# A change to a kernel

A Trainium2 kernel in Tile. Each change is traced through the code before it is run; then its result is given, and at the end why.

## The inputs

From the reference program:

~~~python
D_MODEL = 1024
BATCH = 1
SEQ = 2048
DEPTH = 1
DEC_BATCH = 8
DEC_SEQ = 8
PAST_LEN = 16384
PAGE_SIZE = 128
N_MIXERS = 4
NH = 4
GROUP_WIDTH = D_MODEL // N_MIXERS
HEAD_DIM = GROUP_WIDTH // NH
MIX_WIDTH = N_MIXERS * GROUP_WIDTH
D_FF = 4 * D_MODEL
EPS = 1e-6
RWKV_R_W = 32
RWKV_R_A = 32
RWKV_R_G = 64
RWKV_GN_EPS = 64e-5
GLA_R = 16
GLA_CHUNK = 16
GLA_GATE_NORM = 16.0
DN_CONV = 4
DN_CHUNK = 64
SSM_STATE = 128
SSM_GROUPS = 2
SSM_CONV = 4
SSM_CHUNK = 64
SSM_XBC = GROUP_WIDTH + 2 * SSM_GROUPS * SSM_STATE
RWKV_SIZES = (GROUP_WIDTH, GROUP_WIDTH, GROUP_WIDTH, RWKV_R_W, RWKV_R_A, RWKV_R_G)
GLA_SIZES = (GROUP_WIDTH, GROUP_WIDTH, GROUP_WIDTH, GROUP_WIDTH, GLA_R)
DN_SIZES = (3 * GROUP_WIDTH, GROUP_WIDTH, NH, NH)
SSM_SIZES = (GROUP_WIDTH, SSM_XBC, NH)
RWKV_COLS = sum(RWKV_SIZES)
GLA_COLS = sum(GLA_SIZES)
DN_COLS = sum(DN_SIZES)
SSM_COLS = sum(SSM_SIZES)
IN_SIZES = (RWKV_COLS, GLA_COLS, DN_COLS, SSM_COLS)
P_TOTAL = sum(IN_SIZES)
F32 = jnp.float32
~~~

The reference program's inputs, by name, type and shape:

~~~text
x_prompt: float32 [1, 2048, 1024]
x_sample: float32 [8, 8, 1024]
state_rwkv_shift: float32 [1, 8, 896]
state_rwkv_wkv: float32 [1, 8, 4, 64, 64]
state_gla: float32 [1, 8, 4, 64, 64]
state_dn_conv: float32 [1, 8, 3, 768]
state_dn: float32 [1, 8, 4, 64, 64]
state_ssm_conv: float32 [1, 8, 3, 768]
state_ssm: float32 [1, 8, 4, 64, 128]
c_prompt: float32 [1, 1024]
c_sample: float32 [8, 1024]
ada_w: float32 [1, 1024, 6144]
ada_b: float32 [1, 6144]
norm1_w: float32 [1, 1024]
norm2_w: float32 [1, 1024]
w_in: float32 [1, 1024, 3996]
w_out: float32 [1, 1024, 1024]
w_up: float32 [1, 1024, 4096]
w_down: float32 [1, 4096, 1024]
rwkv_mu: float32 [1, 896]
rwkv_w0: float32 [1, 256]
rwkv_w2: float32 [1, 32, 256]
rwkv_a0: float32 [1, 256]
rwkv_a2: float32 [1, 32, 256]
rwkv_g2: float32 [1, 64, 256]
rwkv_k_k: float32 [1, 256]
rwkv_k_a: float32 [1, 256]
rwkv_r_k: float32 [1, 256]
rwkv_ln_w: float32 [1, 256]
rwkv_ln_b: float32 [1, 256]
gla_gk_w2: float32 [1, 16, 256]
gla_gk_b: float32 [1, 256]
gla_norm_w: float32 [1, 256]
dn_conv_w: float32 [1, 4, 768]
dn_A_log: float32 [1, 4]
dn_dt_bias: float32 [1, 4]
dn_norm_w: float32 [1, 256]
ssm_conv_w: float32 [1, 4, 768]
ssm_conv_b: float32 [1, 768]
ssm_dt_bias: float32 [1, 4]
ssm_A_log: float32 [1, 4]
ssm_D: float32 [1, 4]
ssm_norm_w: float32 [1, 256]
final_norm_w: float32 [1024]
~~~

## The kernel

This version passes the check below. Parts that the changes do not touch are left out, as marked.

~~~python
import math
from contextlib import ExitStack
import numpy as np
import concourse.bass as bass
import concourse.tile as tile
from concourse import mybir
F32 = mybir.dt.float32
F32R = mybir.dt.float32r
U8 = mybir.dt.uint8
AF = mybir.ActivationFunctionType
ALU = mybir.AluOpType
AX = mybir.AxisListType
D = 1024
KT = 8
T_P = 2048
T_S = 64
NT = T_P + T_S
# ... lines 18 to 21 left out
F_BLOCKS = [[(0, 352)], [(352, 360)], [(712, 350), (1062, 350)], [(1412, 350), (1762, 350)]]
AW = 360
AUX_T = 2
WR, WH, WL = 4, 3, 3
A_SLOTS = [[("a0", "a1") if (i > 0) == (q > 0) else ("a2", "a3") for q in range(len(p))] for i, p in enumerate(A_PASSES)]
PCOLS = {"ada_b": 0, "norm1": 48, "norm2": 56, "final": 64}
NPP = 72
class Dense:
    def __init__(self, es, tc, io):
        self.tc, self.nc, self.io = tc, tc.nc, io
        nc = self.nc
        self.const = es.enter_context(tc.tile_pool(name="const", bufs=1))
        self.wp = es.enter_context(tc.tile_pool(name="wpool", bufs=1))
        self.ps = es.enter_context(tc.tile_pool(name="dps", bufs=DPS, space=bass.MemoryType.PSUM))
        self.dram = es.enter_context(tc.tile_pool(name="dram", bufs=1, space=bass.MemoryType.DRAM))
        self.uid = self.lo_i = self.mod_i = 0
        self.held = self.aux = self.w_dma = self.xalloc = None
        self.a_rstd = {}
        nc.scalar.preload_act_table_set("exp_and_others")
        c = self.const
        self.ident = c.tile([128, 128], F32, name="ident")
        nc.sync.dma_start(self.ident, io["c_ident"])
        self.ones = c.tile([128, 128], F32, name="ones")
        nc.vector.memset(self.ones, 1.0)
        self.pp = c.tile([128, NPP], F32, name="pp")
        nc.sync.dma_start(self.pp, io["pp"])
        self.biases = {}
        self.x2 = self.dram.tile([128, KT, NT], F32, name="x2d")
# ... lines 50 to 64 left out
    def psum(self, tag="d"):
        if self.aux is None:
            return self.ps.tile([128, 512], F32, tag="d", name=self.n("psd"))
        pool, bufs = (self.ps, DPS) if tag == "d" else (self.aux, dict(t=AUX_T, e=5 - AUX_T)[tag])
        return pool.tile([128, 512], F32, tag=tag, name=self.n("ps" + tag), bufs=bufs)
    def d2(self, tag="d2", bufs=None):
        return self.sb.tile([128, self.W], F32, tag=tag, name=self.n(tag), bufs=bufs or self.temps)
    def act(self, tags, w, bufs=1):
        return [self.sb.tile([128, KT, w], F32R, tag=tag, name=self.n(tag), bufs=bufs) for tag in tags]
    def wload(self, src):
        nc, out = self.nc, []
        for h in range(2):
            raw = self.wp.tile([128, 512], F32, tag="wr", name=self.n("wr"), bufs=WR)
            hi = self.wp.tile([128, 512], F32R, tag="wh", name=self.n("wh"), bufs=WH)
            lo = self.wp.tile([128, 512], F32R, tag="wl", name=self.n("wl"), bufs=WL)
            self.w_dma = nc.sync.dma_start(raw, src[:, h * 512 : h * 512 + 512]).ins.name
            nc.scalar.copy(hi, raw)
            self.lo_i += 1
            self.lo_eng[self.lo_i % len(self.lo_eng)].tensor_tensor(out=lo, in0=raw, in1=hi.bitcast(F32), op=ALU.subtract)
# ... lines 84 to 88 left out
    def mm3(self, ps, w, ks, first=True, last=True, **kw):
        nc = self.nc
        whi, wlo = w
        for i, (xh, xl) in enumerate(ks):
# ... lines 93 to 103 left out
    def ada(self, raw, halves, psum, tmp):
        nc, c = self.nc, self.const
        self.ada_raw, self.ada_halves, self.ada_psum, self.ada_tiles = raw, halves, psum, []
        cT = tmp[:, 0:256].rearrange("p (k b) -> p k b", b=32)
# ... lines 108 to 110 left out
        sg = tmp[:, 256:328].rearrange("p (k b) -> p k b", b=9)
# ... lines 112 to 115 left out
        self.fold4 = tmp[:, 328:337]
# ... lines 117 to 125 left out
    def ada_part(self, i):
        nc = self.nc
        g, k = (1, 0, 2, 3, 4, 5)[i // 8], i % 8
        raw = self.ada_raw()
        for h in range(2):
            d = nc.sync.dma_start(raw[h], self.io["ada_w"][g, k][:, h * 512 : h * 512 + 512])
            if self.w_dma:
                self.after_w(d)
        self.ada_tiles.append(raw)
# ... lines 135 to 138 left out
        for k, w in enumerate(self.ada_tiles):
# ... lines 140 to 155 left out
    def rstd_bc(self, s, n):
# ... lines 157 to 159 left out
        blocks = [(j, min(bw, n - j * bw)) for j in range(nb)]
        ps = self.psum("t")
        c = self.sb.tile([128, 4], F32, tag="rsc", name=self.n("rsc"), bufs=2)
        for j, m in blocks:
# ... lines 164 to 170 left out
        for j, m in blocks:
            nc.tensor.matmul(ps[:, j * bw : j * bw + m], lhsT=c[:m, j : j + 1].to_broadcast([m, 128]),
                             rhs=self.ident[:m, :m], start=True, stop=True)
        r = self.d2("rstd", 2)
        nc.scalar.copy(r[:, :n], ps[:, :n])
        return r
    def pow(self, ap, ex, p0=0):
        e = self.bias(ex)[p0 : p0 + ap.shape[0]]
        self.nc.gpsimd.tensor_tensor(out=ap, in0=ap, in1=e.to_broadcast(list(ap.shape)), op=ALU.pow)
# ... lines 180 to 185 left out
    def sumsq(self, s, x, first):
# ... lines 187 to 189 left out
        else:
            q = self.d2()[:, : x.shape[1]]
# ... lines 192 to 197 left out
    def modulate(self, src, r, A, shb, t0, n, hi, lo):
        nc = self.nc
        ns = self.split_cols(t0, n)
        for k in range(KT):
            x = self.xload(src, k, t0, n)
            t = self.d2()
# ... lines 204 to 206 left out
            if self.mod_eng() is nc.gpsimd:
# ... lines 208 to 211 left out
                nc.scalar.activation(hi[:, k, ns:n], t[:, ns:n], AF.Identity, bias=sh)
                nc.vector.scalar_tensor_tensor(out=lo[:, k, ns:n], in0=t[:, ns:n], scalar=sh,
                                               in1=hi[:, k, ns:n].bitcast(F32), op0=ALU.add, op1=ALU.subtract)
            if ns:
                xs = x[:, :ns]
                nc.vector.tensor_tensor(out=xs, in0=xs, in1=r[:, :ns], op=ALU.mult)
                nc.vector.tensor_tensor(out=self.b8(xs), in0=self.b8(xs), in1=self.m8(A[:, k, 1:9]), op=ALU.mult)
                nc.vector.tensor_tensor(out=self.b8(xs), in0=self.b8(xs), in1=self.m8(self.mod[:, shb + k, 1:9]), op=ALU.add)
                nc.scalar.copy(hi[:, k, :ns], xs)
                nc.vector.tensor_tensor(out=lo[:, k, :ns], in0=xs, in1=hi[:, k, :ns].bitcast(F32), op=ALU.subtract)
    def hold(self, tile):
        self.held = []
        for k in range(KT):
            self.held.append(tile(k))
            self.xget(self.held[k], self.io["xT"], k, *A_PASSES[0][0])
    def xget(self, t, src, k, t0, n):
        self.nc.sync.dma_start(t[:, :n], src[:, k, t0 : t0 + n])
    def xload(self, src, k, t0, n):
        if t0 == 0 and self.held is not None:
            return self.held[k]
        t = self.d2("xp", self.xs) if self.xalloc is None else self.xalloc()
        self.xget(t, src, k, t0, n)
        return t
    def stage_A(self, i, store, between):
        nc = self.nc
        acts = []
        for q, (t0, n) in enumerate(A_PASSES[i]):
            hi, lo = self.act(A_SLOTS[i][q], n)
            if (t0, n) not in self.a_rstd:
                self.norm_A(t0, n)
            self.modulate(self.io["xT"], self.a_rstd[t0, n], self.A1, 0, t0, n, hi, lo)
            acts.append((t0, n, hi, lo))
            self.held = None
        for j, ct in enumerate([31] + list(range(31))):
            between(j)
            if i + 1 < len(A_PASSES) and j in (16, 22)[: len(A_PASSES[i + 1])]:
                self.norm_A(*A_PASSES[i + 1][j == 22])
            for (t0, n, _, _), ps in zip(acts, self.project(self.io["w_in"][ct], [(n, hi, lo) for _, n, hi, lo in acts])):
                o = self.d2("uo", 2)
                nc.scalar.copy(o[:, :n], ps)
                store(ct, t0, n, o)
    def norm_A(self, t0, n):
        s = self.d2("ssum", 2)
        for k in range(KT):
            self.sumsq(s[:, :n], self.xload(self.io["xT"], k, t0, n)[:, :n], k == 0)
        self.a_rstd[t0, n] = self.rstd_bc(s, n)
    def gated_add(self, dst, ps, base, ct, ns, n):
        nc = self.nc
        nc.vector.scalar_tensor_tensor(out=dst[:, ns:n], in0=ps[:, ns:n], scalar=self.mod[:, base + ct, 0:1], in1=dst[:, ns:n],
                                       op0=ALU.mult, op1=ALU.add)
        if ns:
# ... lines 263 to 273 stand in the diff
                    ps = self.psum("t")
                    for k in range(4):
                        if k % 2 == 0:
                            yc = yload(t0 + j, m, q * 2 + k // 2)
                        nc.tensor.transpose(ps[:, k * m : k * m + m], yc[:m, k % 2 * 128 : k % 2 * 128 + 128], self.ident[:m, :m])
                    p3 = ps[:, : 4 * m].rearrange("p (k m) -> p k m", m=m)
                    h = hi[:, q * 4 : q * 4 + 4, j : j + m]
                    nc.scalar.copy(h, p3)
                    nc.vector.tensor_tensor(out=lo[:, q * 4 : q * 4 + 4, j : j + m], in0=p3, in1=h.bitcast(F32), op=ALU.subtract)
            s = self.d2("ssum", 2)
            for ct in range(KT):
                ps, = self.project(self.io["w_out"][ct], [(n, hi, lo)], "e")
                x = self.xload(self.io["xT"], ct, t0, n)
                self.gated_add(x, ps, 16, ct, self.split_cols(t0, n), n)
                nc.sync.dma_start(self.x2[:, ct, t0 : t0 + n], x[:, :n])
                self.sumsq(s[:, :n], x[:, :n], ct == 0)
            rs.append((s, n))
        return rs
    def F_mod(self, bi, rs, htags, hbufs=1):
        hs = []
        for (t0, n), r in zip(F_BLOCKS[bi], [self.rstd_bc(s[:, :n], n) for s, n in rs]):
            hi, lo = self.act(htags, n, hbufs)
            self.modulate(self.x2, r, self.A2, 24, t0, n, hi, lo)
            hs.append((n, hi, lo))
        return hs
    def split(self, hi, lo, x):
        nc = self.nc
        nc.scalar.copy(hi, x)
        self.lo_i += 1
        self.lo_eng[self.lo_i % len(self.lo_eng)].tensor_tensor(out=lo, in0=x, in1=hi.bitcast(F32), op=ALU.subtract)
    def forms_x(self, bi, rs, slot):
        nc = self.nc
        (ta, n), (tb, _) = F_BLOCKS[bi]
        ra, rb = [self.rstd_bc(s[:, :n], n) for s, n in rs]
        out = [tuple(slot(2 * i + j).bitcast(F32R).rearrange("p (k n) -> p k n", k=4) for j in range(2)) for i in range(7)]
        for k in range(4):
            q = {}
            for name, kk, t0, r in (("11", k, ta, ra), ("12", k, tb, rb), ("22", k + 4, tb, rb), ("21", k + 4, ta, ra)):
                x = self.xload(self.x2, kk, t0, n)
                t = self.d2()[:, :n]
                nc.vector.scalar_tensor_tensor(out=t, in0=x[:, :n], scalar=self.A2[:, kk, 0:1], in1=r[:, :n], op0=ALU.mult, op1=ALU.mult)
                nc.scalar.activation(t, t, AF.Identity, bias=self.mod[:, 24 + kk, 0:1])
                q[name] = t
            sub = lambda a, b, eng: (lambda o: (eng.tensor_tensor(out=o, in0=a, in1=b, op=ALU.subtract), o)[1])(self.d2()[:, :n])
            put = lambda i, x: self.split(out[i][0][:, k], out[i][1][:, k], x)
            put(0, q["11"])
            t1 = sub(q["12"], q["11"], nc.vector)
            t2 = sub(q["22"], t1, nc.vector)
            put(1, t2)
            put(2, q["21"])
            put(3, sub(q["22"], q["12"], nc.gpsimd))
            put(4, t1)
            put(5, sub(q["21"], t2, nc.gpsimd))
            put(6, q["22"])
        return out
    def forms_w(self, srcs, wide):
        nc = self.nc
        raw = []
        for src in srcs:
            for h in range(2):
                t = self.wp.tile([128, 512], F32, tag="wr", name=self.n("wr"), bufs=WR)
                nc.sync.dma_start(t[:, :wide], src[:, h * wide : h * wide + wide])
                raw.append(t[:, :wide])
        a11, a12, a21, a22 = raw
# ... lines 338 to 341 left out
        def parts(x):
            hi = self.wp.tile([128, 512], F32R, tag="wh", name=self.n("wh"), bufs=WH)[:, :wide]
# ... lines 344 to 346 left out
        yield parts(a11)
        s1 = comb(a21, a22, ALU.add)
        s2 = comb(s1, a11, ALU.subtract)
        yield parts(s2)
        yield parts(a12)
        yield parts(comb(a11, a21, ALU.subtract))
        yield parts(s1)
        yield parts(a22)
        yield parts(comb(a12, s2, ALU.subtract))
    def quad(self, srcs, wide, blocks, read):
        ps = {}
        for i, w in enumerate(self.forms_w(srcs, wide)):
            bank, first = (0, 1, 0, 1, 2, 1, 2)[i], i in (0, 1, 4)
            for b, n, xs in blocks:
                if first:
                    ps[b, bank] = self.psum("de"[b])[:, :n]
                p = ps[b, bank]
                hi, lo = xs[i]
                self.mm3(p, w, [(hi[:, k], lo[:, k]) for k in range(wide // 128)], first, True, skip_group_check=True)
                read(b, i, p)
    def up_quad(self, pair, blocks, tmp, out):
        nc = self.nc
        held = {}
        def read(b, i, p):
            n = p.shape[1]
            t = lambda tag: tmp(b, tag)[:, :n]
            if i == 0:
                s = held[b, "s"] = t("s")
                nc.scalar.copy(s, p)
                return
            if i in (1, 3):
                u = held[b, i] = t("u" if i == 1 else "v")
                nc.vector.tensor_tensor(out=u, in0=p, in1=held[b, "s"], op=ALU.add)
                return
            r = t("r")
            if i == 2:
                nc.scalar.activation(r, p, AF.Relu)
            else:
                nc.vector.tensor_tensor(out=r, in0=p, in1=held[b, {4: 3, 5: "s", 6: 1}[i]], op=ALU.add)
                nc.scalar.activation(r, r, AF.Relu)
            nc.scalar.activation(r, r, AF.Square)
            row, col = {2: (0, 0), 4: (1, 1), 5: (1, 0), 6: (0, 1)}[i]
            out(2 * pair + row, 2 * b + col, r)
        self.quad([self.io["w_up"][2 * pair + i] for i in range(2)], 512, blocks, read)
    def F_up(self, bi, hs, ftile, cc):
        nc = self.nc
        tiles = F_BLOCKS[bi]
        b0 = tiles[0][0]
        f = []
        for j in range(4):
            fh, fl = ftile(j)
            for (t0, n), ps in zip(tiles, self.project(self.io["w_up"][cc * 4 + j], hs)):
                o = t0 - b0
                r = self.d2()
                nc.scalar.activation(r[:, :n], ps, AF.Relu)
                nc.scalar.activation(r[:, :n], r[:, :n], AF.Square)
                nc.scalar.copy(fh[:, o : o + n], r[:, :n])
# ... lines 404 to 415 stand in the diff
    def F_down2(self, tiles, f, acc, cc):
        for c2 in range(4):
            w = self.wload(self.io["w_down"][cc, c2])
            for ci in range(2):
                ct = c2 * 2 + ci
                for i, (o, n) in enumerate(tiles):
                    ps = self.psum("de"[i % 2])[:, :n]
                    self.mm3(ps, w[ci], [(fh[:, o : o + n], fl[:, o : o + n]) for fh, fl in f])
                    self.gated_add(acc[ct][:, o : o + n], ps, 40, ct, 0, n)
    def F_end2(self, acc, t0, o, n):
        nc = self.nc
        s = self.d2("ssum", 2)
        for ct in range(KT):
            self.sumsq(s[:, :n], acc[ct][:, o : o + n], ct == 0)
        r = self.rstd_bc(s, n)
        tail = t0 + n == NT
        for ct in range(KT):
            a = acc[ct][:, o : o + n]
            if tail and ct in (2, 5):
                nc.scalar.activation(a, a, AF.Copy, scale=self.P("final", ct))
                nc.gpsimd.tensor_tensor(out=a, in0=a, in1=r[:, :n], op=ALU.mult)
            else:
                nc.vector.scalar_tensor_tensor(out=a, in0=a, scalar=self.P("final", ct), in1=r[:, :n], op0=ALU.mult, op1=ALU.mult)
            nc.sync.dma_start(self.io["yT"][:, ct, t0 : t0 + n], a)
    def F_down(self, bi, f, acc, cc, one=None):
        tiles = F_BLOCKS[bi]
        b0 = tiles[0][0]
        for c2 in range(4):
            w = self.wload(self.io["w_down"][cc, c2])
            for ci in range(2):
                ct = c2 * 2 + ci
                for t0, n in tiles if one is None else [one]:
                    o = t0 - b0
                    ps = self.psum()[:, :n]
                    self.mm3(ps, w[ci], [(fh[:, o : o + n], fl[:, o : o + n]) for fh, fl in f])
                    self.gated_add(acc[:, ct, o : o + n], ps, 40, ct, self.split_cols(t0, n), n)
    def F_acc(self, bi, acc):
        tiles = F_BLOCKS[bi]
        b0, n_all = tiles[0][0], sum(n for _, n in tiles)
        self.nc.sync.dma_start(acc, self.x2[:, :, b0 : b0 + n_all])
    def F_end(self, bi, acc, one=None):
        nc = self.nc
        tiles = F_BLOCKS[bi]
        b0 = tiles[0][0]
        for t0, n in tiles if one is None else [one]:
            o = t0 - b0
            s = self.d2("ssum", 2)
            for ct in range(KT):
                self.sumsq(s[:, :n], acc[:, ct, o : o + n], ct == 0)
            r = self.rstd_bc(s, n)
            tail = t0 + n == NT
            for ct in range(KT):
                a = acc[:, ct, o : o + n]
                if tail and ct in (2, 5):
                    nc.scalar.activation(a, a, AF.Copy, scale=self.P("final", ct))
                    nc.gpsimd.tensor_tensor(out=a, in0=a, in1=r[:, :n], op=ALU.mult)
                else:
                    nc.vector.scalar_tensor_tensor(out=a, in0=a, scalar=self.P("final", ct), in1=r[:, :n], op0=ALU.mult, op1=ALU.mult)
                if ct % 4 == 3 or tail:
                    c = ct if tail else ct - 3
                    nc.sync.dma_start(self.io["yT"][:, c : ct + 1, t0 : t0 + n], acc[:, c : ct + 1, o : o + n])
# ... lines 477 to 487 left out
class Slots:
    def __init__(self, pool):
        self.pool, self.lane = pool, "2"
# ... lines 491 to 495 left out
    def tile(self, shape, dt, tag, name, bufs=1):
        tag = self.tag(tag)
        return self.pool.tile(shape, dt, tag=tag, name=name, bufs=BUFS.get(tag, bufs))
class Mix:
    def __init__(self, K, es, pcols, const):
        self.K, self.tc, self.nc, self.io = K, K.tc, K.nc, K.io
        nc = self.nc
        self.pc = pcols
        self.sb = Slots(es.enter_context(self.tc.tile_pool(name="mix", bufs=1)))
        self.ps = es.enter_context(self.tc.tile_pool(name="mps", bufs=1, space=bass.MemoryType.PSUM))
        self.const = c = const
        self.mp = c.tile([128, pcols["_n"]], F32, name="mp")
        self.nb = c.tile([128, 2, 256], F32, name="nb")
        self.lw = c.tile([128, 256], F32, name="lw")
        self.mk = c.tile([128, 192], F32, name="mk")
        self.x0 = c.tile([128, 256], F32, name="x0")
        self.hm = self.mk[:, 0:2]
        self.m_incl = self.mk[:, 64:128]
        self.m_strict = self.mk[:, 128:192]
# ... lines 515 to 532 left out
    def solve(self, NB, tag, blk=32, merge=True):
# ... lines 534 to 540 left out
        tmp = self.sb.tile([128, 8, 32], F32, tag="Xt", name=self.n("Xt"), bufs=1)
        nc.vector.tensor_copy(X, self.v3(self.x0, 32))
        for j in range(31, 0, -1):
# ... lines 544 to 548 left out
            nc.vector.tensor_tensor(out=tmp[:, :n, :w], in0=X[:, a:hi, j : j + 1].to_broadcast([128, n, w]),
                                    in1=MM[:, j, lo:j].unsqueeze(1).to_broadcast([128, n, w]), op=ALU.mult)
            nc.vector.tensor_tensor(out=X[:, a:hi, lo:j], in0=X[:, a:hi, lo:j], in1=tmp[:, :n, :w], op=ALU.add)
# ... lines 552 to 578 left out
    def init(self):
        nc, c = self.nc, self.const
        for t, src in ((self.mp, self.io["mp"]), (self.mk, self.io["c_masks"]), (self.lw, self.io["lw"]), (self.nb, self.io["nb"][:, 0:2]),
                       (self.x0, self.io["c_x0"])):
# ... lines 583 to 639 left out
    def gates(self, od):
# ... lines 641 to 668 left out
        for tt in range(2):
# ... lines 670 to 673 left out
            pl = self.psum()
            nc.tensor.matmul(pl, lhsT=self.m_seg, rhs=r.rearrange("p k h i -> p (k h i)"), start=True, stop=True)
            Lt = L[:, tt].rearrange("p k x -> p (k x)")
            nc.scalar.activation(Lt, pl, AF.Exp)
# ... lines 678 to 698 left out
    def conv_silu(self, uload, ct, hi, wb, bias, t0, outs):
# ... lines 700 to 708 left out
        for q in range(2):
            w = lambda i: self.cw[:, wb + q * 4 + i : wb + q * 4 + i + 1]
            if bias is None:
# ... lines 712 to 735 left out
    def gdn(self, uload, yout, t0, od=None, gt=None):
# ... lines 737 to 751 left out
        for i, src in enumerate((qT, kT)):
# ... lines 753 to 781 left out
        for p, (qo, ko) in enumerate(((0, 64), (192, 128))):
# ... lines 783 to 787 left out
        for hh in range(2):
            hr = 64 * hh
            ps = self.psum()
            for tt in range(2):
                for pr in range(2):
                    x = (tt * 2 + pr) * 128
                    for j, src in enumerate((kT, qT)):
# ... lines 795 to 802 left out
            qs = slice(hh * 4, hh * 4 + 4)
# ... lines 804 to 845 left out
    def head_norm(self, yN, R, nt, d, sc, eps, eps_ap, wi, z):
# ... lines 847 to 854 left out
        if eps_ap is None:
# ... lines 856 to 861 left out
        if z is not None:
            nc.gpsimd.tensor_tensor(out=yN, in0=yN, in1=z, op=ALU.mult)
    def ssd(self, uload, yout, t0, od=None, gt=None):
# ... lines 865 to 888 left out
        x4 = xD.rearrange("p t (h d) -> p t h d", d=64)
        nc.gpsimd.tensor_tensor(out=x4, in0=x4, in1=D4, op=ALU.mult)
# ... lines 891 to 909 left out
        py = self.psum()
# ... lines 911 to 940 left out
    def gla(self, uload, yout, t0, od=None, gt=None):
# ... lines 942 to 959 left out
        for i, x in enumerate((q, k, v)):
# ... lines 961 to 1020 left out
        for hh in range(2):
            hs = slice(64 * hh, 64 * hh + 64)
# ... lines 1023 to 1051 left out
        for p in range(2):
            pv = self.psum()
            rows = slice(64 * p, 64 * p + 64)
# ... lines 1055 to 1081 left out
    def rwkv_init(self):
# ... lines 1083 to 1089 left out
        nc.vector.tensor_scalar(out=h[:, 2:4], in0=P("a0", 0, 2), scalar1=0.5, scalar2=None, op0=ALU.mult)
# ... lines 1091 to 1139 left out
    def rwkv(self, uload, yout, t0, od=None, gt=None):
# ... lines 1141 to 1212 left out
        W4 = Wx.rearrange("p (a two) b -> p a two b", two=2)
        Wi4, r4, kh4, k24 = self.v3(Wi, 128), q4(r), q4(kh), q4(k2)
        for par, dst in enumerate(first(AR)):
# ... lines 1216 to 1218 left out
        for par, dst in enumerate(first(KB)):
# ... lines 1220 to 1232 left out
        for p in range(2):
            o, b = 64 * p, 64 * (1 - p)
            ca = 64 * (1 - p)
            for hh in range(2):
# ... lines 1237 to 1244 left out
                qs = slice(hh * 4, hh * 4 + 4)
# ... lines 1246 to 1260 left out
        self.gn_fold(128, 2, [(slice(0, 64), VP[0:64, :, 0]), (slice(64, 128), VP[64:128, :, 1])], bonus, gN, gc)
# ... lines 1262 to 1308 left out
    def group_norm(self, yN, R, nt, gN, c, src=None, sq=None):
# ... lines 1310 to 1313 left out
        y0 = y4 if src is None else self.v3(src, 64)
        sq = (self.t() if sq is None else sq)[0:R, : nt * 256].rearrange("p (a b) -> p a b", b=64)
# ... lines 1316 to 1339 left out
    def s_inter(self, st, act, slots):
# ... lines 1341 to 1343 left out
        for pr in range(2):
            for b in range(8):
                for hh in range(2):
                    hs = slice(64 * hh, 64 * hh + 64)
# ... lines 1348 to 1360 left out
    def rwkv_s(self, uload):
# ... lines 1362 to 1438 left out
        for hh in range(2):
            hs = slice(64 * hh, 64 * hh + 64)
# ... lines 1441 to 1444 left out
            qs = slice(hh * 2, hh * 2 + 2)
# ... lines 1446 to 1475 left out
        for pr in range(2):
            py = self.psum()
            for hh in range(2):
                hd = pr * 2 + hh
                vx = self.s_expand(VP[:, hd * 64 : hd * 64 + 64], slice(0, 128))
# ... lines 1481 to 1486 left out
        self.gn_fold(64, 1, [(slice(0, 64), VP[0:64].unsqueeze(1))], ns[0:64, 0:4], gN[0:64, 0:1], gc)
        self.group_norm(yN, 64, 1, gN[0:64, 0:1], gc)
        self.s_yout(yN, 0)
    def gates_s(self, od):
# ... lines 1491 to 1513 left out
        pl = self.psum()
        nc.tensor.matmul(pl, lhsT=self.m8_seg, rhs=r.rearrange("p k i -> p (k i)"), start=True, stop=True)
        Lf = L.rearrange("p k x -> p (k x)")
        nc.scalar.activation(Lf, pl, AF.Exp)
# ... lines 1518 to 1538 left out
    def conv_silu_s(self, uload, ct, hi, wb, bias, init):
# ... lines 1540 to 1543 left out
        for q in range(2):
# ... lines 1545 to 1548 left out
            if bias is None:
# ... lines 1550 to 1568 left out
    def gdn_s(self, uload, gt):
# ... lines 1570 to 1613 left out
        for hh in range(2):
            hs = slice(64 * hh, 64 * hh + 64)
            ps = self.psum()
            for pr in range(2):
                for j, src in enumerate((kT[hs, pr, 0:64], qT[hs, pr])):
# ... lines 1619 to 1622 left out
            qs = slice(hh * 2, hh * 2 + 2)
# ... lines 1624 to 1649 left out
        self.s_update(S0, lambda hd: kN[64:128, hd * 64 : hd * 64 + 64], lambda hd: w[64:128, hd * 64 : hd * 64 + 64], slice(64, 128),
# ... lines 1651 to 1666 left out
    def ssd_s(self, uload, gt):
# ... lines 1668 to 1676 left out
        R = slice(0, 64)
# ... lines 1678 to 1696 left out
        for i, tag in enumerate(("KQ", "MM")):
# ... lines 1698 to 1707 left out
        py = self.psum()
# ... lines 1709 to 1718 left out
        for i, Z0 in enumerate(Zh):
            zv = Z0.rearrange("p b h d -> p (b h) d")
            nc.gpsimd.tensor_tensor(out=zv, in0=zv, in1=el[:, 16 * i : 16 * i + 16].unsqueeze(2).to_broadcast([128, 16, 64]), op=ALU.mult)
        for hd in range(4):
# ... lines 1723 to 1725 left out
            for i, Z0 in enumerate(Zh):
                nc.vector.tensor_tensor(out=Z0[:, :, hd], in0=Z0[:, :, hd], in1=self.v3(ps[:, 256 * i : 256 * i + 256], 64), op=ALU.add)
        for i, Z0 in enumerate(Zh):
# ... lines 1729 to 1733 left out
    def gla_s(self, uload, od):
# ... lines 1735 to 1751 left out
        for i, x in enumerate((q, k, v)):
            for j in range(2):
                uload(x[:, j].rearrange("p (b x) -> p b x", x=8), TG + 2 * i + j)
        R = slice(0, 64)
# ... lines 1756 to 1763 left out
        nc.scalar.activation(E, b8, AF.Exp, scale=i16, bias=l8)
        nc.vector.tensor_tensor(out=q1, in0=q, in1=E, op=ALU.mult)
        E = v2()
        nc.scalar.activation(E, b8, AF.Exp, scale=-i16)
        nc.vector.tensor_tensor(out=k1, in0=k, in1=E, op=ALU.mult)
        E = v2()
        g8 = lambda ap: fl(ap).rearrange("p (a b) -> p a b", b=8)
        last = g8(b8)[:, :, 7:8]
        nc.vector.tensor_tensor(out=g8(E), in0=last.to_broadcast([128, 16, 8]), in1=g8(b8), op=ALU.subtract)
        nc.scalar.activation(E, E, AF.Exp, scale=i16)
        nc.vector.tensor_tensor(out=k7, in0=k, in1=E, op=ALU.mult)
        el = self.t()[:, :16]
        nc.scalar.activation(el.unsqueeze(2), last, AF.Exp, scale=i16)
        A = self.t()[R, :256].rearrange("p (a b) -> p a b", b=64)
        nc.gpsimd.memset(A, 0.0)
        for hh in range(2):
            hs = slice(64 * hh, 64 * hh + 64)
            ps = self.psum()
            for pr in range(2):
                nc.tensor.matmul(ps[R, pr * 64 : pr * 64 + 64], lhsT=k1[hs, pr], rhs=q1[hs, pr], start=True, stop=True)
            nc.vector.copy_predicated(A[:, hh * 2 : hh * 2 + 2], self.m8i.unsqueeze(1).to_broadcast([64, 2, 64]), self.v3(ps[R, 0:128], 64))
        ps = self.psum()
        for pr in range(2):
            nc.tensor.transpose(ps[R, pr * 128 : pr * 128 + 128], k7[:, pr], self.K.ident)
        kN = self.p2("Na")[R, 0]
        nc.scalar.copy(kN, ps[R, 0:256])
        S0 = self.s_state("gla0", "AR")
        ti = self.s_inter(S0, q1.unsqueeze(2), 1)
        po = self.psum()
        for pr in range(2):
            nc.tensor.matmul(po[R, pr * 128 : pr * 128 + 128], lhsT=ti[:, pr, 0], rhs=self.K.ident, start=(pr == 0), stop=False, skip_group_check=True)
        for hd in range(4):
            nc.tensor.matmul(po[R, hd * 64 : hd * 64 + 64], lhsT=A[:, (hd % 2) * 2 + hd // 2], rhs=vN[:, hd * 64 : hd * 64 + 64],
                             start=False, stop=(hd == 3), skip_group_check=True)
        yN = self.p2("yN")[:, 0:1]
        nc.scalar.copy(yN[R, 0], po[R, 0:256])
        e4 = el.rearrange("p (r b) -> p r b", r=2)
        self.s_update(S0, lambda hd: kN[:, hd * 64 : hd * 64 + 64], lambda hd: vN[:, hd * 64 : hd * 64 + 64], R,
                      lambda pr: e4[:, pr].unsqueeze(2), "s_gla")
        z = self.gate_s(uload, TG + 6)
        self.head_norm(yN, 64, 1, 64, 1.0, EPS, None, 2, z)
        self.s_yout(yN, 1)
MC = [("mu", 7), ("w0", 2), ("a0", 2), ("k_k", 2), ("k_a", 2), ("r_k", 2), ("gk_b", 2), ("dn_cw", 24), ("ssm_cw", 24), ("ssm_cb", 6)]
def mcols():
    o, d = 0, {}
    for n, w in MC:
        d[n] = o
        o += w
    d["_n"] = o
    return d
SAMPLE = 0
# ... lines 1815 to 1821 stand in the diff
class Lanes:
    def __init__(self, tc):
        self.tc, self.cur = tc, None
        self.at = {"1": 0, "2": 0, "dense": 1000000}
    def level(self):
        self.at["1"] = self.at["2"] = max(self.at["1"], self.at["2"])
    def use(self, lane):
        if self.cur:
            self.at[self.cur] = self.tc.cur_priority
        self.cur = lane
        self.tc.cur_priority = self.at[lane]
def build(tc, io):
    nc = tc.nc
    with ExitStack() as es:
        lo = [nc.gpsimd, nc.vector]
        lanes = Lanes(tc)
        lanes.use("dense")
        K = Dense(es, tc, io)
        tiles = [tn for p in A_PASSES for tn in p]
        u_d = [[K.dram.tile([128, n], F32, name=f"u{ct}_{i}") for i, (_, n) in enumerate(tiles)] for ct in range(32)]
        y_d = [K.dram.tile([S if b < 8 else T_S, D], F32, name=f"yd{b}") for b in range(9)]
        def store(ct, t0, n, o):
            i = [t for t, _ in tiles].index(t0)
            nc.sync.dma_start(u_d[ct][i], o[:, :n])
            if i == 0:
                nc.sync.dma_start(io["u_s"][ct], o[:, 0:T_S])
            if i == len(tiles) - 1:
                nc.sync.dma_start(io["u_p"][ct], o[:, n - 3 : n])
        def pieces(t0, n):
            for i, (a, w) in enumerate(tiles):
                lo, hi = max(t0, a), min(t0 + n, a + w)
                if lo < hi:
                    yield i, lo - a, lo - t0, hi - lo
        def uload(dst, ct, t0, n, rows=128):
            for i, a, o, w in pieces(T_S + t0, n):
                nc.sync.dma_start(dst[:, o : o + w], u_d[ct][i][0:rows, a : a + w])
        def uload_s(dst, ct):
            (i, a, _, w), = pieces(0, T_S)
            nc.sync.dma_start(dst, u_d[ct][i][:, a : a + w].rearrange("p (b x) -> p b x", x=8))
        def yout(m, t0, yN):
            nc.sync.dma_start(y_d[t0 // S][:, m * 256 : m * 256 + 256].rearrange("(t p) c -> p t c", p=128), yN)
        def yload(t0, m, q):
            t = (K.d2("xp", K.xs) if K.xalloc is None else K.xalloc())[:, :256]
            for b, a0, a1 in [(8, 0, T_S)] + [(b, T_S + b * S, T_S + b * S + S) for b in range(8)]:
                lo, hi = max(t0, a0), min(t0 + m, a1)
                if lo < hi:
                    nc.sync.dma_start(t[lo - t0 : hi - t0], y_d[b][lo - a0 : hi - a0, q * 256 : q * 256 + 256])
            return t
        p1 = tc.tile_pool(name="phase1", bufs=1, side="right")
        pm = ExitStack()
        p1s = p1.__enter__()
        K.phase(p1s, AW, 3, 3, lo)
        M = Mix(K, pm, mcols(), p1s)
        tags = [("r", t) for t in ("AR", "KB", "KBn", "VP", "G2")] + [("d", t) for t in ("L", "KQ", "MM")]
        turn, more = [0], []
# ... lines 1877 to 1879 left out
        def ada_raw():
            i = turn[0]
            turn[0] += 1
            if 8 <= i < 14:
                if not more:
                    a = p1s.tile([128, 2, 1024], F32, tag="a3 a0 a1".split()[(i - 8) // 2], name=K.n("ada"), bufs=1)
                    more.extend([a[:, 1], a[:, 0]])
                raw = more.pop()
            else:
                who, tag = tags[i % len(tags)]
                M.sb.who(who)
                raw = M.p4(tag, "ada")
            return [raw[:, 0:512], raw[:, 512:1024]]
# ... lines 1893 to 1905 left out
            nc.sync.dma_start(od[:, :T_S], u_d[TO][j][0:48, a : a + w])
            lanes.level()
            lanes.use("2")
            gt = M.gates_s(od)
            for f, lane, x in ((M.rwkv_s, "1", ()), (M.gdn_s, "2", (gt,)), (M.ssd_s, "2", (gt,)), (M.gla_s, "1", (od,))):
                lanes.use(lane)
                f(uload_s, *x)
        M.yout_s = lambda m, yN: nc.sync.dma_start(y_d[8][:, m * 256 : m * 256 + 256], yN[0:T_S, 0])
        done, first = 0, {}
        for i in range(len(A_PASSES)):
            def between(j):
                if i == 0:
                    K.ada_part(16 + j)
                if i == len(A_PASSES) - 1 and j == OUT_AT:
                    first["rs"] = K.F_out(0, yload, ("a0", "a1"))
                if i == len(A_PASSES) - 1 and j == MOD_AT:
                    first["hs"] = K.F_mod(0, first["rs"], ("a0", "a1"))
            K.stage_A(i, store, between)
            if i == 0:
                K.ada_fold(K.A2, "norm2", 32)
                M.init()
                M.sample_init()
            end = sum(n for p in A_PASSES[: i + 1] for _, n in p) - T_S
            while done < 8 and (done + 1) * S <= end:
                t0 = done * S
                lanes.level()
                lanes.use("2")
                od = M.odd(uload, t0, S)
                gt = M.gates(od)
                for f, lane in ((M.rwkv, "1"), (M.gdn, "2"), (M.ssd, "2"), (M.gla, "1")):
                    lanes.use(lane)
                    f(uload, yout, t0, od, gt)
                if done == SAMPLE:
                    sample()
                done += 1
            lanes.use("dense")
        lanes.level()
        lanes.use("1")
        for name, t in (("p_wkv", M.r_Y), ("p_gla", M.g_S[M.g_i]), ("p_dn", M.d_S), ("p_ssm", M.s_Z)):
            nc.sync.dma_start(io[name], t)
        pm.close()
        lanes.use("dense")
        pl = es.enter_context(tc.tile_pool(name="left", bufs=1, side="left", reuse_waits="tile"))
        hs = first["hs"]
        for bi in range(SMALL):
            final = bi == SMALL - 1
            n = F_BLOCKS[bi][0][1]
            acc = p1s.tile([128, KT, n], F32, tag="a2", name=K.n("acc"), bufs=1)
            f0 = p1s.tile([128, 2, 4, n], F32R, tag="a3", name=K.n("f"), bufs=1)
            K.F_acc(bi, acc)
            for cc in range(8):
# ... lines 1957 to 1967 stand in the diff
        W2 = 4 * BIG
        slots = {}
# ... lines 1970 to 1981 stand in the diff
        K.phase(pl, BIG, D2_BUFS, None, lo)
        K.xalloc = lambda: pr.tile([128, BIG], F32, tag="r2", name=K.n("r2"), bufs=4)
        x3 = K.forms_x(two[1], rs2, lambda i: slot(pr, f"z{i}"))
        f_d = [K.dram.tile([128, W2], F32, name=f"fd{i}") for i in range(32)]
        T0 = F_BLOCKS[two[0]][0][0]
# ... lines 1987 to 2025 stand in the diff
def _layout(inp):
    cat = np.concatenate
    v = lambda a: a.reshape(-1, 128).T
    o = {}
    x = cat([inp["x_sample"].reshape(T_S, D), inp["x_prompt"][0]], 0)
    o["xT"] = x.T.reshape(KT, 128, NT).transpose(1, 0, 2)
    c = cat([inp["c_prompt"], inp["c_sample"]], 0)
    o["cT"] = c.T.reshape(KT, 128, 9).transpose(1, 0, 2)
    o["ada_w"] = inp["ada_w"][0].reshape(KT, 128, 6, D).transpose(2, 0, 1, 3)
    w = inp["w_in"][0]
    z = lambda n: np.zeros((D, n), w.dtype)
    g, d, s = 896, 896 + 1040, 896 + 1040 + 1032
    odd = cat([w[:, g + 1024 : g + 1040], z(16), w[:, d + 1024 : d + 1028], w[:, s + 1024 : s + 1028], w[:, d + 1028 : d + 1032], z(84)], 1)
    o["w_in"] = _tiles(cat([w[:, :896], w[:, d : d + 1024], w[:, s + 256 : s + 1024], w[:, s : s + 256], w[:, g : g + 1024], odd], 1))
    o["w_out"] = _tiles(inp["w_out"][0])
    o["w_up"] = _tiles(inp["w_up"][0])
    o["w_down"] = inp["w_down"][0].reshape(8, 4, 128, 4, 2, 128).transpose(0, 3, 2, 4, 1, 5).reshape(8, 4, 128, 1024)
    o["pp"] = cat([v(inp["ada_b"][0]), v(inp["norm1_w"][0]), v(inp["norm2_w"][0]), v(inp["final_norm_w"])], 1)
    conv = lambda a: a.reshape(4, 6, 128).transpose(2, 1, 0).reshape(128, 24)
    o["mp"] = cat([v(inp[n][0]) for n in ("rwkv_mu", "rwkv_w0", "rwkv_a0", "rwkv_k_k", "rwkv_k_a", "rwkv_r_k", "gla_gk_b")]
                  + [conv(inp["dn_conv_w"][0]), conv(inp["ssm_conv_w"][0]), v(inp["ssm_conv_b"][0])], 1)
    nb = np.stack([inp[n][0] for n in ("rwkv_ln_w", "rwkv_ln_b", "dn_norm_w", "ssm_norm_w", "gla_norm_w")])
    o["nb"] = np.broadcast_to(nb[None], (128, 5, 256))
    o["lw"] = cat([inp["rwkv_w2"][0], inp["rwkv_a2"][0], inp["rwkv_g2"][0]], 0)
    n4 = cat([inp[n][0] for n in ("dn_dt_bias", "ssm_dt_bias", "dn_A_log", "ssm_A_log", "ssm_D")])
    o["n4"] = np.broadcast_to(n4[None], (128, 20))
    o["gw"] = inp["gla_gk_w2"][0]
    st = lambda a: a.reshape(8, 2, 2, 64, 64).transpose(2, 3, 1, 0, 4).reshape(128, 2, 8, 64)
    o["wkv0"] = st(inp["state_rwkv_wkv"][0].swapaxes(-1, -2))
    o["gla0"] = st(inp["state_gla"][0])
    o["dn0"] = st(inp["state_dn"][0])
    o["ssm0"] = inp["state_ssm"][0].transpose(3, 0, 1, 2)
    o["shift0"] = inp["state_rwkv_shift"][0].reshape(8, 7, 128).transpose(2, 1, 0)
    cv = lambda a: a.reshape(8, 3, 6, 128).transpose(3, 2, 0, 1)
    o["dnconv0"] = cv(inp["state_dn_conv"][0])
    o["ssmconv0"] = cv(inp["state_ssm_conv"][0])
    return o
def _constants():
    o = {"c_ident": np.eye(128, dtype=np.float32)}
    p, i = np.arange(128)[:, None], np.arange(128)[None]
    j, k = p % 64, np.arange(64)[None]
    m = np.zeros((128, 192), np.float32)
    m[:, 0:1], m[:, 1:2] = p < 64, p >= 64
    m[:, 64:128], m[:, 128:192] = j <= k, j < k
    o["c_masks"] = m
    x0 = np.zeros((128, 8, 32), np.float32)
    for a in range(128):
        for q in range(8):
            x0[a, q, 4 * q + a % 4] = 1
    o["c_x0"] = x0.reshape(128, 256)
    same = p // 64 == i // 64
# ... lines 2077 to 2082 left out
def _results(r):
# ... lines 2084 to 2097 left out
    return tuple(np.ascontiguousarray(a) for a in out)
def kernel(**inputs):
# ... lines 2100 to 2103 left out
    io = {n: nc.dram_tensor(n, a.shape, mybir.dt.from_np(a.dtype), kind="ExternalInput").ap() for n, a in arrays.items()}
    for n, shape in _OUTS.items():
        io[n] = nc.dram_tensor(n, shape, F32, kind="ExternalOutput").ap()
# ... lines 2107 to 2110 left out
~~~

## The check

Each version is built for the chip and then run in the instruction-level simulator with its race detector on. The run must end, and the outputs must be finite and agree with the reference within bounds. A version can fail by a data race, a semaphore race, a deadlock, NaN or inf, wrong values, a read of memory that it has not written, or a refusal by the build. The simulator fills memory that was never written with NaN and refuses most reads of bytes that still belong to an earlier tile. Tile gives a tile its slot at its first write; tiles of one tag take their slots in the order in which the code first writes them, while other ready work may be reordered; a deadlock over slots is found when the kernel is built.

## Change 1, to the kernel above

~~~diff
--- before.py
+++ after.py
@@ -263,11 +263,11 @@
             q = self.d2()[:, :ns]
             nc.vector.tensor_tensor(out=self.b8(q), in0=self.b8(ps[:, :ns]), in1=self.m8(self.mod[:, base + ct, 1:9]), op=ALU.mult)
             nc.vector.tensor_tensor(out=dst[:, :ns], in0=dst[:, :ns], in1=q, op=ALU.add)
-    def F_out(self, bi, yload, ytags, act=None):
+    def F_out(self, bi, yload, ytags, which=slice(None)):
         nc = self.nc
         rs = []
-        for i, (t0, n) in enumerate(F_BLOCKS[bi]):
-            hi, lo = self.act(ytags, n) if act is None else act(ytags[i], n)
+        for t0, n in F_BLOCKS[bi][which]:
+            hi, lo = self.act(ytags, n)
             for j in range(0, n, 128):
                 m = min(128, n - j)
                 for q in range(2):
@@ -404,12 +404,12 @@
                 nc.vector.tensor_tensor(out=fl[:, o : o + n], in0=r[:, :n], in1=fh[:, o : o + n].bitcast(F32), op=ALU.subtract)
             f.append((fh, fl))
         return f
-    def hidden(self, f_d, cc, slot):
+    def hidden(self, f_d, cc, take, raws, parts):
         f = []
         for j in range(4):
-            raw = slot()
+            raw = take(raws)
             self.nc.sync.dma_start(raw.bitcast(F32), f_d[cc * 4 + j])
-            hi, lo = slot(), slot()
+            hi, lo = take(parts), take(parts)
             self.split(hi, lo, raw.bitcast(F32))
             f.append((hi, lo))
         return f
@@ -1815,7 +1815,7 @@
 OUT_AT = 10
 MOD_AT = 26
 D2_BUFS = 10
-SOLO = 2
+SOLO = 4
 SMALL = sum(len(b) == 1 for b in F_BLOCKS)
 NB = max(map(len, F_BLOCKS))
 BIG = max(n for b in F_BLOCKS[SMALL:] for _, n in b)
@@ -1957,11 +1957,14 @@
                 f = K.F_up(bi, hs, lambda j: (f0[:, 0, j], f0[:, 1, j]), cc)
                 if cc == 7:
                     rs = K.F_out(bi + 1, yload, ("a0", "a1"))
+                    if final:
+                        rs2 = K.F_out(bi + 2, yload, ("a0", "a1"), slice(0, 1))
                 K.F_down(bi, f, acc, cc)
             if not final:
                 hs = K.F_mod(bi + 1, rs, ("a0", "a1"))
                 K.F_end(bi, acc)
         K.aux = es.enter_context(tc.tile_pool(name="aux", bufs=1, space=bass.MemoryType.PSUM))
+        rs2 += K.F_out(SMALL + 1, yload, ("a0", "a1"), slice(1, 2))
         K.phase(pl, BIG, D2_BUFS, None, lo)
         K.xalloc = K.d2
         two = (SMALL, SMALL + 1)
@@ -1970,12 +1973,9 @@
         def slot(pool, tag):
             slots[tag] = pool.tile([128, W2], F32R, tag=tag, name=K.n("sl"), bufs=1)
             return slots[tag]
-        def y_act(tags, n):
-            t = [slot(pl, tag).rearrange("p (k n) -> p k n", k=4) for tag in tags]
-            return [HalfTiles(t[:2]), HalfTiles(t[2:])]
-        rs2 = K.F_out(two[1], yload, [["x0", "x1", "x2", "x3"], ["x4", "x5", "x6", "x7"]], y_act)
         x2 = K.forms_x(two[0], rs, lambda i: slot(pl, f"x{i}"))
         K.phase(p1s, AW, 3, 3, lo)
+        K.xalloc = None
         K.F_end(SMALL - 1, acc)
         p1.__exit__(None, None, None)
         pr = es.enter_context(tc.tile_pool(name="right", bufs=1, side="right", reuse_waits="tile"))
@@ -1987,39 +1987,36 @@
         tmp = lambda b, tag: K.xalloc() if tag == "r" and b else K.d2()
         fout = lambda ct, q, r: nc.sync.dma_start(f_d[ct][:, q * BIG : q * BIG + BIG], r)
         blocks = [(0, BIG, x2), (1, BIG, x3)]
-        for p in range(16):
-            K.up_quad(p, blocks[:1] if p < SOLO else blocks, tmp, fout)
-        for p in range(SOLO):
+        late = list(range(16 - SOLO, 16))
+        for p in late:
+            K.up_quad(p, blocks[:1], tmp, fout)
+        for p in range(16 - SOLO):
+            K.up_quad(p, blocks, tmp, fout)
+        for p in late:
             K.up_quad(p, blocks[1:], tmp, fout)
-        free = [f"x{i}" for i in range(12)] + [f"z{i}" for i in range(6, 14)]
+        raws = [f"x{i}" for i in range(4)]
+        free = [f"x{i}" for i in range(4, 12)] + [f"z{i}" for i in range(6, 14)]
         acc = []
         for ct, tag in enumerate(["x12", "x13"] + [f"z{i}" for i in range(6)]):
             t = slot(pl if tag[0] == "x" else pr, tag).bitcast(F32)
             nc.sync.dma_start(t, K.x2[:, ct, T0:])
             acc.append(t)
-        turn = [0]
-        def take():
-            tag = free[turn[0] % len(free)]
-            turn[0] += 1
+        turn = {id(raws): 0, id(free): 0}
+        def take(tags):
+            tag = tags[turn[id(tags)] % len(tags)]
+            turn[id(tags)] += 1
             return slot(pl if tag[0] == "x" else pr, tag)
         tiles4 = [(i * BIG, BIG) for i in range(4)]
-        f = K.hidden(f_d, 0, take)
+        f = K.hidden(f_d, 0, take, raws, free)
         for cc in range(8):
             cur = f
             if cc < 7:
-                f = K.hidden(f_d, cc + 1, take)
+                f = K.hidden(f_d, cc + 1, take, raws, free)
                 K.F_down2(tiles4, cur, acc, cc)
-        for i, (o, n) in enumerate(tiles4):
-            K.F_down2([(o, n)], cur, acc, 7)
-            K.F_end2(acc, T0 + o, o, n)
-class HalfTiles:
-    def __init__(self, halves):
-        self.halves = halves
-    def __getitem__(self, key):
-        p, k = key[0], key[1]
-        if isinstance(k, int):
-            return self.halves[k // 4][(p, k % 4) + tuple(key[2:])]
-        return self.halves[k.start // 4][(p, slice(k.start % 4, k.start % 4 + k.stop - k.start)) + tuple(key[2:])]
+        for part in (tiles4[:2], tiles4[2:3], tiles4[3:]):
+            K.F_down2(part, cur, acc, 7)
+            for o, n in part:
+                K.F_end2(acc, T0 + o, o, n)
 def _tiles(w):
     k, c = w.shape
     return w.reshape(k // 128, 128, c // 128, 128).transpose(2, 1, 0, 3).reshape(c // 128, 128, k)
~~~

### Trace

1. The hunks in the diff's order.
 - `F_out`: the `act` argument becomes `which`, a slice over `F_BLOCKS[bi]`. hi and lo always come from `self.act(ytags, n)`.
 - `hidden`: one `slot` callable becomes `take(raws)` and `take(parts)`.
 - `SOLO` goes from 2 to 4.
 - At cc == 7 of the last small block, a second call `rs2 = K.F_out(bi + 2, ..., slice(0, 1))` is added. After the aux pool is opened, `rs2 += K.F_out(SMALL + 1, ..., slice(1, 2))` runs, still before `K.phase(pl, ...)`. Tags touched: a0, a1, xp, ssum, d2, wr, wh, wl, PSUM d, t, e.
 - The old F_out on pl slots x0 to x7 and the class `HalfTiles` go.
 - `K.xalloc = None` is added before `K.F_end`.
 - The up_quad order, the tag lists for the hidden tiles and the grouping of the last F_down2 change.

2. Indices of the new F_out calls. F_BLOCKS has lengths 1, 1, 2, 2, so SMALL = 2. The last small trip has bi = 1 and bi + 2 = 3, which equals SMALL + 1. slice(0, 1) gives (1412, 350) and slice(1, 2) gives (1762, 350). The call `K.F_out(bi + 1, ...)` gives both tiles of block 2, (712, 350) and (1062, 350). `rs2` is bound at bi = 1 and is a list, so `+=` is legal. All four tiles are covered once, and x2 is written for each column range before forms_x loads it. Indices hold.

3. Slots of a0 and a1. Each F_out trip takes new a0 and a1 tiles, bufs = 1. The earlier pair is read last by the eighth projection of its own trip, so reuse is ordered provided each trip can finish. That depends on the other tags, taken next.

4. The ssum tag: how many tiles are alive? F_out holds `s = self.d2("ssum", 2)` and appends it with `rs.append((s, n))`. d2 allocates `self.sb.tile(... tag=tag ... bufs=bufs or self.temps)`, so there are two slots per pool. At the last small trip the visible pool is the phase-1 one, set by `K.phase(p1s, AW, 3, 3, lo)`; the next printed phase call is `K.phase(pl, ...)`, after both new calls. The tiles in code order are:
 - s1 for (712), in `rs`;
 - s2 for (1062), in `rs`;
 - s3 for (1412), in `rs2`, new in this pool;
 - s4 for (1762), in `rs2`, new in this pool.
 With two slots, s1 and s2 take both. s3's first write, the sumsq with `ct == 0`, needs s1 released.

5. Who reads s1 last? `rs` is consumed by `x2 = K.forms_x(two[0], rs, ...)`, through `self.rstd_bc(s[:, :n], n) for s, n in rs`. That stands after both new F_out calls in code order. bi = 1 is final, so `if not final: hs = K.F_mod(...)` does not read it. A release depends on all accessors of the tile, so s3 waits for forms_x's reader of s1.

6. Can that reader be moved ahead of s3's write? It needs s1, which is complete, and a PSUM tile: `ps = self.psum("t")` in rstd_bc. By then `K.aux` is set, so this is an aux tile of tag t with AUX_T = 2 slots. Tiles of one tag are first written in code order. The t tiles in front of it belong to `K.F_out(SMALL + 1, ..., slice(1, 2))`: per 128-column piece, two tiles written by `nc.tensor.transpose(ps[...], yc...)`. With n = 350 there are three pieces, so six t tiles go first. The question becomes whether those six can be written while s3 is blocked.

7. Their input `yc` comes from `yload`, which takes `K.d2("xp", K.xs)` because xalloc is None at that point in the printed code. Its xp tiles stand behind those of the slice(0, 1) call. In that call each ct does `x = self.xload(self.io["xT"], ct, t0, n)`, also an xp tile (t0 = 1412, so not the held branch), then gated_add, the store to x2, and `self.sumsq(s[:, :n], x[:, :n], ct == 0)`.
 - ct = 0: x takes an xp slot. Its sumsq is the first write of s3 and is blocked, so x stays live.
 - ct = 1 and ct = 2: their sumsq adds to s3, so each is blocked behind ct = 0 and keeps its x.
 - ct = 3: with the printed phase argument 3 for the xp buffers, no slot is free. The loads for ct = 3 to 7 cannot be written.
 Even if the count were up to 8, the eight x tiles would all remain live and the next yload would find none.

8. So the yload of the slice(1, 2) call gets no xp slot and its transposes never write their t tiles. The t tile of forms_x's rstd_bc stays behind them, so s1 is not read and s3 gets no slot. The circle is s3's slot, s1's reader, tag t order, tag xp order, sumsq into s3. The a0 slot closes the same circle: hi for (1762) waits for the ct = 7 projection of (1412), which cannot drain.

9. Was step 4 too strict, in that the passing code also had four sums? There `rs2 = K.F_out(two[1], ...)` ran after `K.phase(pl, ...)`, so its two tiles lay in the pl pool under the same tag, and s1 and s2 alone filled phase 1's two slots. F_end's ssum in phase 1 came after forms_x. The count really rises from two to four in one pool. The body of `phase` and part of sumsq's are left out; the printed call order and `K.F_end` after a renewed `K.phase(p1s, ...)` show that phase selects the pool.

10. The rest. `hidden` takes 4 raw tags and 8 part tags per call; `free` holds 8 + 8 = 16, two calls' worth, so cur and the next f fit; the next call's parts come after cur's readers, F_down2. The `turn` dict is keyed by id of lists that stay alive. Quads 12 to 15 run b = 0 early and b = 1 last; all 32 f_d tiles get both halves before hidden reads them. `K.xalloc = None` precedes F_end, which loads no x, and is set again before forms_x(two[1]). tiles4[:2], [2:3], [3:] cover four tiles; banks "de"[i % 2] stay valid. These close.

11. Weighing: one fault is found, a cycle over slots that holds on every schedule because it rests on tag order and on buffer counts. Such a cycle is found while the kernel is built, before any wrong value or race could show. The forecast is that scheduling stops with a deadlock at the ssum tile of the first new F_out call.

Verdict before the run: it deadlocks (chance of passing: 4 in 100).

### Result

The version deadlocked.

~~~text
DeadlockException: Deadlock detected!
Tile ssum_4888_26746 (needed by I-26788, InstActivation from kernel.py::189) is waiting for a slot of tag 'ssum' of pool 'phase1' (bufs=2); all of that tag's slots are held by ssum_4704_25896, ssum_4796_26323.
Tile xp_4949_27046 (needed by I-27047, InstDMACopy from kernel.py::228) is waiting for a slot of tag 'xp' of pool 'phase1' (bufs=3); all of that tag's slots are held by xp_4896_26784, xp_4931_26958, xp_4940_27002.
Tile d2_4932_26962 (needed by I-26963, InstActivation from kernel.py::192) is waiting for a slot of tag 'd2' of pool 'phase1' (bufs=3); all of that tag's slots are held by d2_4905_26830, d2_4914_26874, d2_4923_26918.
Tile wh_5025_27382 (needed by I-27385, InstTensorCopy from kernel.py::81) is waiting for a slot of tag 'wh' of pool 'wpool' (bufs=3); all of that tag's slots are held by wh_5014_27334, wh_5017_27340, wh_5022_27376.
Tile wr_5042_27469 (needed by I-27472, InstDMACopy from kernel.py::80) is waiting for a slot of tag 'wr' of pool 'wpool' (bufs=4); all of that tag's slots are held by wr_5024_27381, wr_5030_27419, wr_5033_27425, wr_5039_27463.
If the tiles on a line above must be live at the same time, raise bufs= for their tag or give some of them another tag.
  line 2104, in kernel: with tile.TileContext(nc, schedule_with_timeline_sim=True) as tc:
~~~

## Trying a fix

Step 4 found it: `ssum_4704` and `ssum_4796` are `rs` and hold phase1's bufs=2; `ssum_4888` opens `rs2`. More phase1 slots would not suffice, because `forms_x(two[1], rs2, ...)` reads after `p1.__exit__`. The `rs2` sums can go in `pl`, where the passing version kept them.

~~~diff
--- before.py
+++ after.py
@@ -264,5 +264,5 @@
             nc.vector.tensor_tensor(out=self.b8(q), in0=self.b8(ps[:, :ns]), in1=self.m8(self.mod[:, base + ct, 1:9]), op=ALU.mult)
             nc.vector.tensor_tensor(out=dst[:, :ns], in0=dst[:, :ns], in1=q, op=ALU.add)
-    def F_out(self, bi, yload, ytags, which=slice(None)):
+    def F_out(self, bi, yload, ytags, which=slice(None), sums=None):
         nc = self.nc
         rs = []
@@ -281,5 +281,5 @@
                     nc.scalar.copy(h, p3)
                     nc.vector.tensor_tensor(out=lo[:, q * 4 : q * 4 + 4, j : j + m], in0=p3, in1=h.bitcast(F32), op=ALU.subtract)
-            s = self.d2("ssum", 2)
+            s = self.d2("ssum", 2) if sums is None else sums()
             for ct in range(KT):
                 ps, = self.project(self.io["w_out"][ct], [(n, hi, lo)], "e")
@@ -1947,4 +1947,5 @@
         lanes.use("dense")
         pl = es.enter_context(tc.tile_pool(name="left", bufs=1, side="left", reuse_waits="tile"))
+        sums = lambda: pl.tile([128, BIG], F32, tag="ssum", name=K.n("ssum"), bufs=2)
         hs = first["hs"]
         for bi in range(SMALL):
@@ -1959,5 +1960,5 @@
                     rs = K.F_out(bi + 1, yload, ("a0", "a1"))
                     if final:
-                        rs2 = K.F_out(bi + 2, yload, ("a0", "a1"), slice(0, 1))
+                        rs2 = K.F_out(bi + 2, yload, ("a0", "a1"), slice(0, 1), sums)
                 K.F_down(bi, f, acc, cc)
             if not final:
@@ -1965,5 +1966,5 @@
                 K.F_end(bi, acc)
         K.aux = es.enter_context(tc.tile_pool(name="aux", bufs=1, space=bass.MemoryType.PSUM))
-        rs2 += K.F_out(SMALL + 1, yload, ("a0", "a1"), slice(1, 2))
+        rs2 += K.F_out(SMALL + 1, yload, ("a0", "a1"), slice(1, 2), sums)
         K.phase(pl, BIG, D2_BUFS, None, lo)
         K.xalloc = K.d2
~~~

Phase1 then holds two sums and `pl` two, so the first sumsq of `rs2` has a slot and the xp and d2 queues drain. `pl` is open before the loop and outlives `forms_x(two[1])`; F_end2 takes its ssum slots afterwards. The tag is likely the size it had before, so space should not grow. The remaining risk is a second cycle or left-out line that the first deadlock hid, in the new quad and hidden order. Chance of passing: 85 in 100.

The patched version passed the check.

The run confirms that keeping the `rs2` sums in `pl` cures the fault; the patched version was not run on a chip. The reason given for "More phase1 slots would not suffice" is not shown to hold: a tile's release depends on all its accessors, and a read coded after `p1.__exit__` is one of them. Whether two more phase-1 `ssum` slots would build was not run. No part of the change is given up.

## Why change 1 failed

A tile's release waits for all its accessors, and tiles of one tag are first written in code order, as the check's text says. So a blocked accumulator cannot wait for a reader that stands behind its own blocked work. The deadlock itself shows that the reader did not overtake. That the order of the `t` tiles held it back comes from the code in step 6: the message lists no `t` tile, and the line of `rstd_bc` that reads `s` is left out. Before the change, the printed phase calls put the later pair of sums in `pl`, away from the first pair.

On a chip. The build stops while the instructions are being ordered, so no program exists and nothing reaches a chip.

The trace in hindsight. The forecast was right, and steps 4 to 6 decided it. The patched version's pass bears out step 10's conclusion for the other hunks, as far as the check reaches. Step 7 is false in part. For ct = 1 and ct = 2 the add into s3 is blocked, but "keeps its x" is false: the squares go into `q = self.d2()`, so x for ct = 1 to 3 is released and three d2 tiles are held instead. "The loads for ct = 3 to 7 cannot be written" likely should be ct = 6 and 7; the xp holders fit ct = 0, 4 and 5. "the eight x tiles would all remain live" is wrong for the same reason: with eight slots only ct = 0 and 4 to 7 would hold one, so "the next yload would find none" is wrong as well. Step 8's a0 circle, "hi for (1762) waits for the ct = 7 projection of (1412), which cannot drain", is false too: the `wh` holders, by their name numbers, likely belong to the `slice(1, 2)` call, so the ct = 7 weights were already released and its matmuls had read a0, and no a0 wait is listed. The result settles xp bufs=3 and the pool, doubts that rested on the left-out phase body.

To carry over. When a call that keeps its accumulator for a later reader is moved under another active pool, count that tag's unread tiles there against its bufs, and check that the reader of the oldest one does not stand behind the blocked work.
